# A change to a kernel

A Trainium2 kernel in raw Bass. Each change is traced through the code before it is run; then its result is given, and at the end why.

## The inputs

From the reference program:

~~~python
D_MODEL = 2048
BATCH = 1
SEQ = 256
DEPTH = 2
N_MIXERS = 2
GRID_W = 64
NORM_EPS = 1e-6
MLSTM_HEADS = 4
MLSTM_V_DIM = D_MODEL // MLSTM_HEADS
MLSTM_QK_DIM = MLSTM_V_DIM // 2
MLSTM_CHUNK = 128
MLSTM_F_BIAS_LO = 3.0
MLSTM_F_BIAS_HI = 6.0
MLSTM_IN = 2 * MLSTM_HEADS * MLSTM_QK_DIM + 2 * MLSTM_HEADS * MLSTM_V_DIM + 4 * MLSTM_HEADS
ATTN_HEAD_DIM = 128
ATTN_Q_HEADS = D_MODEL // ATTN_HEAD_DIM
ATTN_KV_HEADS = 4
ATTN_GROUPS = ATTN_Q_HEADS // ATTN_KV_HEADS
ATTN_Q_BLOCK = 128
ROPE_THETA = 10000.0
ATTN_IN = (ATTN_Q_HEADS + 2 * ATTN_KV_HEADS) * ATTN_HEAD_DIM
PEER_HEADS = 8
PEER_N_KEYS = 128
PEER_EXPERTS = PEER_N_KEYS ** 2
PEER_TOPK = 16
PEER_QUERY_DIM = 256
PEER_HALF = PEER_QUERY_DIM // 2
PEER_TOKEN_BLOCK = 128
PEER_V_SCALE = PEER_HEADS ** -0.5
kernel_name = "hybrid_mlstm_axialgqa_peer_encoder"
_drawn_inputs = setup_inputs
def setup_inputs(seed: int = 0) -> dict:
    key = jax.random.key(seed)
    ks = jax.random.split(key, 17)
    n_a = (DEPTH + N_MIXERS - 1) // N_MIXERS
    n_b = DEPTH // N_MIXERS
    f32 = jnp.float32
    nrm = lambda k, shape, scale: jax.random.normal(k, shape, f32) * scale
    gain = lambda k, shape: 1.0 + 0.05 * jax.random.normal(k, shape, f32)
    nq = ATTN_Q_HEADS * ATTN_HEAD_DIM
    f_bias = jnp.linspace(MLSTM_F_BIAS_LO, MLSTM_F_BIAS_HI, MLSTM_HEADS, dtype=f32)
    base = jnp.array([0.0, 1.0, 0.0, 1.0], f32)[:, None] * f_bias[None, :]
    return {
        'x': nrm(ks[0], (BATCH, SEQ, D_MODEL), 1.0),
        'ln_mix': gain(ks[1], (DEPTH, D_MODEL)),
        'ln_ffn': gain(ks[2], (DEPTH, D_MODEL)),
        'mlstm_w_in': nrm(ks[3], (n_a, D_MODEL, MLSTM_IN), D_MODEL ** -0.5),
        'mlstm_gate_bias': base[None] + nrm(ks[4], (n_a, 4, MLSTM_HEADS), 0.1),
        'mlstm_head_norm': gain(ks[5], (n_a, MLSTM_HEADS, MLSTM_V_DIM)),
        'mlstm_w_out': nrm(ks[6], (n_a, MLSTM_HEADS * MLSTM_V_DIM, D_MODEL), (MLSTM_HEADS * MLSTM_V_DIM) ** -0.5),
        'attn_w_in': nrm(ks[7], (n_b, D_MODEL, ATTN_IN), D_MODEL ** -0.5),
        'attn_q_norm': gain(ks[8], (n_b, ATTN_HEAD_DIM)),
        'attn_k_norm': gain(ks[9], (n_b, ATTN_HEAD_DIM)),
        'attn_w_out': nrm(ks[10], (n_b, nq, D_MODEL), nq ** -0.5),
        'peer_wq': nrm(ks[11], (DEPTH, D_MODEL, PEER_HEADS * PEER_QUERY_DIM), D_MODEL ** -0.5),
        'peer_k1': nrm(ks[12], (DEPTH, PEER_N_KEYS, PEER_HALF), PEER_HALF ** -0.5),
        'peer_k2': nrm(ks[13], (DEPTH, PEER_N_KEYS, PEER_HALF), PEER_HALF ** -0.5),
        'peer_u': nrm(ks[14], (DEPTH, PEER_EXPERTS, D_MODEL), D_MODEL ** -0.5),
        'peer_v': nrm(ks[15], (DEPTH, PEER_EXPERTS, D_MODEL), PEER_V_SCALE),
    }
def setup_inputs(seed=0):
    import zlib
    import numpy as np
    out = dict(_drawn_inputs(seed))
    spreads = {}
    factors = {'attn_q_norm': 4.857, 'attn_k_norm': 4.643}
    for name, (base, spread) in spreads.items():
        noise = np.random.default_rng([zlib.crc32(name.encode()), seed]).standard_normal(out[name].shape)
        drawn = base * np.exp(spread * noise) if base else spread * noise
        out[name] = __import__('jax').numpy.asarray(drawn.astype(out[name].dtype))
    for name, factor in factors.items():
        out[name] = (out[name] * factor).astype(out[name].dtype)
    return out
~~~

## The kernel

This version passes the check below. Parts that the changes do not touch are left out, as marked.

~~~python
import concourse.bass as bass
from concourse import mybir
from contextlib import ExitStack
import numpy as np
F32 = mybir.dt.float32
U32 = mybir.dt.uint32
ALU = mybir.AluOpType
ACT = mybir.ActivationFunctionType
AX = mybir.AxisListType
P = 128
GRID_W = 64
EPS = 1e-6
# ... lines 13 to 16 left out
C_ID, C_IOTA, C_POW = 0, 128, 144
# ... lines 18 to 25 left out
def constants():
# ... lines 27 to 33 left out
    for d in range(2):
        for b in range(2):
            t = (b * P + r)[:, None]
            seen = (s[None, :] <= t) if d == 0 else (s[None, :] >= t)
# ... lines 38 to 52 left out
class Steps:
    def __init__(self, eng, sem):
        self.eng, self.sem, self.n, self.loop = eng, sem, 0, 0
    def did(self, ins):
        self.n += 1
        ins.then_inc(self.sem, 1)
        return self.loop + self.n
    def need(self, count):
        self.eng.wait_ge(self.sem, count)
def trunk_kernel(nc, consts, x, ln_mix, ln_ffn, m_w_in, m_gate_bias, m_head_norm, m_w_out,
                 a_w_in, a_q_norm, a_k_norm, a_w_out, wq, k1T, k2T, u_tab, v_tab, out):
    D = x.shape[-1]
    KT = D // P
    NB = x.shape[1] // P
    T = NB * P
    M_HEADS, M_V = m_head_norm.shape[1:]
    M_QK = M_V // 2
    NQK, NV = M_HEADS * M_QK, M_HEADS * M_V
    DH = a_q_norm.shape[-1]
    A_HEADS = a_w_out.shape[1] // DH
    A_KV = (a_w_in.shape[2] // DH - A_HEADS) // 2
    HEADS = wq.shape[2] // (2 * P)
# ... lines 75 to 79 left out
    UNITS = NB * HEADS
    assert SLOT == D and NB == 2 and T == 256 and M_V == CH and DH == P
    with ExitStack() as ctx:
# ... lines 83 to 96 left out
        keysT = sb("keysT", 2 * P)
        qkgain = sb("qkgain", 2 * P)
        ident = const[:, C_ID:C_ID + P]
        tri = [shared[:, M_TRI + d * P:M_TRI + (d + 1) * P] for d in range(2)]
        ones = shared[:, M_ONES:M_ONES + P]
        iota = const[:, C_IOTA:C_IOTA + 16]
        xb = [x_sb[:, b * D:(b + 1) * D] for b in range(NB)]
        actT = actT_sb[:, :].rearrange("p (k t) -> p k t", t=T)
# ... lines 105 to 107 left out
        EXPERTS = u_tab.shape[1]
        u_rows, v_rows = (t.rearrange("l e d -> (l e) d") for t in (u_tab, v_tab))
        banks = [ctx.enter_context(nc.psum_tensor(f"bank{i}", [P, CH], F32)) for i in range(8)]
        acc, trb, mis = banks[0:4], banks[4:6], banks[6:8]
        consts_in, shared_in, gain_in = sem("consts_in"), sem("shared_in"), sem("gain_in")
        x_in = [sem("x_in0"), sem("x_in1")]
        keys_in, wg_in, qkg_in = sem("keys_in"), sem("wg_in"), sem("qkg_in")
# ... lines 115 to 126 left out
        h_full, h_out, msh_ready, rh_ready, h_ready = (sem(n) for n in ("h_full", "h_out", "msh_ready", "rh_ready", "h_ready"))
        sq_ready, msq_ready, rq_ready, qk_ready = (sem(n) for n in ("sq_ready", "msq_ready", "rq_ready", "qk_ready"))
        as_full, amax_ready, ap_ready, an_ready, o_full, o_out = (sem(n) for n in ("as_full", "amax_ready", "ap_ready", "an_ready", "o_full", "o_out"))
        wq_landed = [sem("wq_landed0"), sem("wq_landed1")]
        rq_full, rq_out, rt_full, rt_out, sc_full, sc_out = (sem(n) for n in ("rq_full", "rq_out", "rt_full", "rt_out", "sc_full", "sc_out"))
        top_ready, gexp_ready, idx_ready, idx_taken = (sem(n) for n in ("top_ready", "gexp_ready", "idx_ready", "idx_taken"))
# ... lines 133 to 141 left out
        m_h = mproj[:, :, 0:NV]
# ... lines 143 to 161 left out
        scores = arena[:, 2 * D:4 * D]
        scores_bh = scores.rearrange("p (b r) -> p b r", b=NB)
        wq_slot = [arena[:, (4 + i) * D:(5 + i) * D].rearrange("p (k n) -> p k n", n=2 * P) for i in range(2)]
# ... lines 165 to 170 left out
        q_nat, q_T, onehot = tile(2 * 2 * P), tile(2 * 2 * P), tile(512)
        scur, srep, cand, crep = tile(2 * P), tile(2 * P), tile(256), tile(256)
        t_val, t_idx, t_idf = tile(32), tile(32, U32), tile(32)
        c_top, c_pos, c_ab, sel_if = tile(16), tile(16, U32), tile(32, U32), tile(32)
        negmax, g_exp, g_sum, g_rec, gate_next, gate_cur = tile(1), tile(16), tile(1), tile(1), tile(16), tile(16)
        idx_next = sb("idx_next", 16, U32)
# ... lines 177 to 180 left out
        GR = {}
# ... lines 182 to 191 left out
        def wait_groups(eng, first, n):
            for par in range(2):
                last = max((g for g in range(first, first + n) if g % 2 == par), default=None)
                if last is not None:
                    eng.wait_ge(tr_out[par], last // 2 + 1)
# ... lines 197 to 202 left out
        def norm_dst(g):
# ... lines 204 to 214 left out
        def settle(eng):
            eng.sem_inc(waits_passed["pool" if eng is pool_engine[0] else "dve"], 1)
# ... lines 217 to 219 left out
        def _(sp):
# ... lines 221 to 226 left out
            def load_chunks(w, first, n, after=None):
                def load_pair(pair, after=None):
                    for par in range(2):
                        if par and after is not None:
                            after()
                        for j in range(4):
# ... lines 233 to 235 left out
                            sp.dma_start(ring[4 * par + j].rearrange("p (k n) -> p k n", n=CH),
                                         src.rearrange("(k p) n -> p k n", p=P)).then_inc(w_landed[4 * par + j], 16)
# ... lines 238 to 241 left out
            def load_queries(l):
                keys = [k1T, k2T]
                for i in range(2):
                    if l:
                        sp.wait_ge(sc_out, HEADS + 1)
                    sp.dma_start(keysT[:, i * P:(i + 1) * P], keys[i][l]).then_inc(keys_in, 16)
                half = D // 2
                def load(h):
                    for i in range(2):
                        sp.dma_start(wq_slot[i], wq[l, i * half:(i + 1) * half, bass.ds(h * (2 * P), 2 * P)]
                                     .rearrange("(k p) n -> p k n", p=P)).then_inc(wq_landed[i], 16)
                load(0)
                with sp.Fori(1, HEADS) as h:
                    sp.wait_ge(rq_full, h + (l * (HEADS + 1) + 1))
# ... lines 256 to 258 left out
            sp.wait_ge(h_ready, 8)
# ... lines 260 to 262 left out
            sp.wait_ge(u_used, NU + UNITS * TOPK)
            load_chunks(a_w_in[0], *W_CH["a_in"], after=lambda: sp.wait_ge(v_used, NVS + UNITS * TOPK))
            load_chunks(a_w_out[0], *W_CH["a_out"])
            sp.wait_ge(o_full, A_HEADS)
# ... lines 267 to 272 left out
        def _(pool):
# ... lines 274 to 278 left out
            def norm(s):
                for b in range(NB):
                    pool.wait_ge(ms_ready, 2 * s + b + 1)
                    rsqrt_of(rstd[:, b:b + 1], ms[:, b:b + 1], 1).then_inc(rstd_ready, 1)
            def gathers(l):
# ... lines 284 to 286 left out
                with pool.Fori(0, UNITS // 2) as pair:
                    for par in range(2):
                        gu = pair * 2 + (l * UNITS + par)
                        pool.wait_ge(idx_ready, gu + 1)
                        settle(pool)
                        nc.gpsimd.tensor_copy(idx_cur[par][:, :], idx_next[:, :]).then_inc(idx_taken, 1)
                        pool.wait_ge(idx_taken, gu + 1)
                        for k in range(TOPK):
                            pool.wait_ge(u_used, gu * TOPK + (k + 1))
# ... lines 296 to 300 left out
                            pool.wait_ge(v_used, gu * TOPK + (k + 1))
# ... lines 302 to 319 left out
        def _(act):
            st = Steps(act, act_done)
# ... lines 322 to 334 left out
            def copy_groups(name, b, dst):
                for g in range(4 * b, 4 * b + 4):
                    if (GR[name] + g) % 2 == 0:
                        copy_group(act, copy, GR[name] + g, dst(g))
            def project(dst, first, pair0, pair1, func=ACT.Copy):
                with act.Fori(pair0, pair1) as pair:
                    for par in range(2):
                        for b in range(NB):
                            if b == 0:
                                act.wait_ge(first_full, pair * 2 + (first + par + 1))
                            else:
                                act.wait_ge(w_used, pair * 8 + (8 + 4 * (first + par) + 4))
                            nc.scalar.activation(dst[:, b, bass.ds(pair * (2 * CH) + par * CH, CH)],
                                                 acc[2 * par + b][:, :], func).then_inc(acc_out, 1)
# ... lines 349 to 374 left out
            for i in range(8):
                act.wait_ge(h_full, i + 1)
                b, head = i // 4, i % 4
                nc.scalar.copy(m_h[:, b, head * M_V:(head + 1) * M_V], acc[i % 4][:, :]).then_inc(h_out, 1)
# ... lines 379 to 383 left out
            def peer(l):
                def router(h, blocks=slice(0, NB)):
                    n = h + (l * (HEADS + 1) + 1) if blocks != slice(0, 1) else l * (HEADS + 1)
                    lo, hi = blocks.start, blocks.stop
                    act.wait_ge(rq_full, n + 1)
                    nc.scalar.copy(q_nat[:, lo * 2 * P:hi * 2 * P], mis[0][:, lo * 2 * P:hi * 2 * P]).then_inc(rq_out, 1)
                    act.wait_ge(rt_full, n + 1)
                    q_t = [t.rearrange("p (s t) -> p s t", s=2)[:, :, lo * P:hi * P] for t in (q_T[:, :], trb[0][:, :])]
                    nc.scalar.copy(*q_t).then_inc(rt_out, 1)
                    act.wait_ge(sc_full, n + 1)
                    nc.scalar.copy(scores_bh[:, blocks, bass.ds(h * (2 * P), 2 * P)],
                                   mis[1][:, lo * 2 * P:hi * 2 * P].rearrange("p (b n) -> p b n", b=hi - lo)).then_inc(sc_out, 1)
                def gate_exp(gu):
                    act.wait_ge(top_ready, gu + 1)
                    nc.scalar.activation(g_exp[:, :], c_top[:, :], ACT.Exp, bias=negmax[:, :],
                                         accum_out=g_sum[:, :]).then_inc(gexp_ready, 1)
                def unit(gu, more, groups=GROUPS):
                    for j, (k0, k1) in enumerate(groups):
                        act.wait_ge(tanh_in, gu * 4 + (EXTRA * l + j + 1))
                        nc.scalar.activation(e_th[:, k0:k1], e_in[:, k0:k1], ACT.Tanh, scale=GELU_C).then_inc(tanh_out, 1)
                        act.wait_ge(w_ready, gu * 4 + (EXTRA * l + j + 5))
                        for k in range(k0, k1):
                            act.wait_ge(v_used, gu * TOPK + (k - 4 + NVS + 1))
                            nc.scalar.activation(diag[k % 4][:, :], ident, ACT.Copy,
                                                 scale=e_w[:, k:k + 1]).then_inc(diag_ready, 1)
                        if j == 1 and more:
                            gate_exp(gu + 1)
                def results(b):
                    act.wait_ge(v_used, NVS + (l * UNITS + (b + 1) * HEADS) * TOPK)
# ... lines 413 to 423 stand in the diff
                    act.wait_ge(xn_ready, 4)
                    load_gain(3)
                gate_exp(base)
                with act.Fori(0, HEADS - 1) as h:
                    router(h + 1)
                    unit(h + base, True)
                unit(base + HEADS - 1, True)
                results(0)
                if l == 0:
                    square(2, 0)
                with act.Fori(0, HEADS - 1) as h:
                    unit(h + (base + HEADS), True)
                unit(base + UNITS - 1, False, LAST_GROUPS)
                results(1)
            act.wait_ge(h_ready, 8)
            load_gain(2)
            peer(0)
            copy_groups("n2", 0, norm_dst)
# ... lines 442 to 445 left out
            for c in range(5):
                par = c % 2
# ... lines 448 to 466 left out
            for h in range(A_HEADS + 2):
# ... lines 468 to 479 left out
                if h >= 2:
                    act.wait_ge(o_full, h - 1)
                    nc.scalar.copy(actT[:, h - 2, :], acc[(h - 2) % 4][:, 0:T]).then_inc(o_out, 1)
            peer(1)
        @block.tensor
        def _(pe):
            mm, tp = nc.tensor.matmul, nc.tensor.transpose
# ... lines 487 to 489 left out
            def norm(s, name, b):
                pe.wait_ge(xn_ready, 2 * s + b + 1)
                transposes(name, xn[b], b)
            def transposes(name, src, b, ready=None):
                for q in range(4):
                    g = GR[name] + 4 * b + q
                    if ready is not None:
                        pe.wait_ge(ready, 4 * b + q + 1)
                    wait_bank(pe, g)
                    for i in range(4):
                        f = 4 * q + i
# ... lines 501 to 514 stand in the diff
                                    last = mm(acc[2 * par + b][:, :], actT[:, QK * j + k, b * P:(b + 1) * P],
                                              ring[4 * par + j][:, k * CH:(k + 1) * CH],
                                              start=(j == 0 and k == 0), stop=(j == 3 and k == QK - 1),
                                              skip_group_check=True)
                                if b == 1:
                                    last.then_inc(w_used, 1)
                            if b == 0:
                                last.then_inc(first_full, 1)
# ... lines 523 to 530 stand in the diff
            for b in range(NB):
                for k in range(KT):
                    last = mm(mis[0][:, b * 16:(b + 1) * 16], actT[:, k, b * P:(b + 1) * P],
                              w_gate[:, k * 16:(k + 1) * 16], start=(k == 0), stop=(k == KT - 1))
            last.then_inc(gates_full, 1)
            project(0, 0, 2)
            pe.wait_ge(shared_in, 16)
            pe.wait_ge(ls_ready, 1)
            for b in range(NB):
                for d in range(2):
                    o = mis[1][:, b * 8 + d * 4:b * 8 + d * 4 + 4]
                    both = b == (1 if d == 0 else 0)
                    last = mm(o, tri[d], gls[:, b * 8 + d * 4:b * 8 + d * 4 + 4], start=True, stop=not both)
# ... lines 544 to 578 left out
            for h in range(M_HEADS):
                wait_bank(pe, GR["pt"] + h)
                pe.wait_ge(p_ready, 2 * h + 2)
                for i in range(4):
                    s, b = i // 2, i % 2
                    last = tp(trb[(GR["pt"] + h) % 2][:, i * P:(i + 1) * P], m_D[:, 2 * h + b, s * P:(s + 1) * P], ident)
# ... lines 585 to 587 left out
            for i in range(8):
                b, head = i // 4, i % 4
                if i >= 4:
                    pe.wait_ge(h_out, i - 3)
                    pe.wait_ge(act_done, i - 3)
                for s in range(NB):
                    last = mm(acc[i % 4][:, :], m_PT[:, head, s, b * P:(b + 1) * P],
                              m_v[:, s, head * M_V:(head + 1) * M_V], start=(s == 0), stop=(s == NB - 1))
                last.then_inc(h_full, 1)
# ... lines 597 to 628 stand in the diff
                           skip_group_check=True)
                def unit(gu, end):
                    for k in range(TOPK):
                        pe.wait_ge(diag_ready, gu * TOPK + (k + 1))
                        pe.wait_ge(v_landed[k % NVS], gu * 32 + (16 * (k // NVS) + 16))
                        for n in range(4):
                            last = mm(acc[n][:, :], diag[k % 4][:, :], v_slot[k % NVS][:, n * CH:(n + 1) * CH],
# ... lines 636 to 650 stand in the diff
                seed(1)
                with pe.Fori(0, HEADS - 1) as h:
                    unit(h + (base + HEADS), False)
                unit(base + UNITS - 1, True)
            peer(0)
            norm(2, "n2", 0)
            pe.wait_ge(x_out, 4 * NB)
            project(16, 0, 3, second=lambda: norm(2, "n2", 1))
# ... lines 659 to 666 left out
            for g in range(8):
                wait_bank(pe, GR["aqT"] + g)
                for i in range(4):
                    h, b = 2 * g + i // 2, i % 2
                    last = tp(trb[(GR["aqT"] + g) % 2][:, i * P:(i + 1) * P], aproj[:, b, h * P:(h + 1) * P], ident)
# ... lines 672 to 674 left out
            def a_scores(h):
                if h >= 2:
                    pe.wait_ge(ap_ready, 2 * (h - 1))
                for b in range(NB):
                    last = mm(mis[h % 2][:, b * T:(b + 1) * T], actT[:, h, b * P:(b + 1) * P],
                              a_kT[:, h // (A_HEADS // A_KV), :], start=True, stop=True, skip_group_check=True)
                last.then_inc(as_full, 1)
# ... lines 682 to 687 stand in the diff
                    wait_bank(pe, g)
                    for i in range(4):
# ... lines 690 to 697 stand in the diff
                    if o >= 4:
                        pe.wait_ge(o_out, o - 3)
                    kv = o // (A_HEADS // A_KV)
                    for s in range(NB):
                        last = mm(acc[o % 4][:, 0:T], aproj[:, s, (A_HEADS + A_KV + kv) * P:(A_HEADS + A_KV + kv + 1) * P],
# ... lines 703 to 709 stand in the diff
            v = nc.vector
            st = Steps(dve, dve_done)
            did, need = st.did, st.need
            copy = v.tensor_copy
            dve.sem_inc(u_used, NU)
            dve.sem_inc(w_ready, 4)
            def norm(s, b, gain_no):
                dve.wait_ge(ssq_ready, 2 * s + b + 1)
                v.tensor_scalar(ms[:, b:b + 1], ssq[:, b:b + 1], 1.0 / D, EPS, ALU.mult, ALU.add).then_inc(ms_ready, 1)
                dve.wait_ge(rstd_ready, 2 * s + b + 1)
                dve.wait_ge(gain_in, 16 * (gain_no + 1))
                v.scalar_tensor_tensor(out=xn[b], in0=xb[b], scalar=rstd[:, b:b + 1], in1=gain[:, :],
                                       op0=ALU.mult, op1=ALU.mult).then_inc(xn_ready, 1)
            def copy_groups(name, groups, dst):
# ... lines 724 to 730 stand in the diff
                            dve.wait_ge(first_full, first + c + 1)
                        else:
# ... lines 733 to 740 stand in the diff
            copy_groups("n0", range(8), norm_dst)
            dve.wait_ge(gates_full, 1)
            dve.wait_ge(wg_in, 32)
            n = did(v.tensor_tensor(g_sb[:, :].rearrange("p (b g) -> p b g", b=NB),
                                    mis[0][:, 0:32].rearrange("p (b g) -> p b g", b=NB),
                                    bias[:, :].unsqueeze(1).to_broadcast([P, NB, 16]), ALU.add))
# ... lines 747 to 751 left out
            v.scalar_tensor_tensor(out=w4(gf), in0=g_f, scalar=-1.0, in1=g_f, op0=ALU.mult, op1=ALU.max).then_inc(exp_in, 1)
# ... lines 753 to 764 left out
            v.scalar_tensor_tensor(out=gls[:, :], in0=gp[:, 0:16], scalar=-2.0, in1=gd[:, 0:16],
                                   op0=ALU.mult, op1=ALU.add).then_inc(ls_ready, 1)
            dve.wait_ge(cum_full, 1)
            did(v.tensor_copy(gB[:, :], mis[1][:, 0:16]))
            v.tensor_tensor(w4(ga), g_i, w4(mis[1]), ALU.subtract).then_inc(a_ready, 1)
# ... lines 770 to 785 left out
            for i in range(8):
                head, b = i // 2, i % 2
                dve.wait_ge(s_full, i + 1)
                for d in range(2):
                    k = (d * M_HEADS + head) * 2 + b
                    dve.wait_ge(decay_ready, k + 1)
                    v.tensor_tensor_reduce(m_D[:, k, :], mis[i % 2][:, 0:T], m_D[:, k, :], M_QK ** -0.5, 0.0,
                                           ALU.mult, ALU.add, m_den[:, k:k + 1]).then_inc(s_used, 1)
# ... lines 794 to 801 left out
            for i in range(8):
                need(st.n - 7 + i)
                v.scalar_tensor_tensor(out=m_D[:, i, :], in0=m_D[:, 8 + i, :], scalar=m_rr[:, 8 + i:9 + i],
                                       in1=m_D[:, i, :], op0=ALU.mult, op1=ALU.add).then_inc(p_ready, 1)
# ... lines 806 to 812 left out
            gated = st.n
            for b in range(NB):
                dve.wait_ge(act_done, 4 * b + 4)
                c = slice(4 * b, 4 * b + 4)
                v.tensor_scalar(h_ms[:, c], h_ssq[:, c], 1.0 / M_V, EPS, ALU.mult, ALU.add).then_inc(msh_ready, 1)
                dve.wait_ge(h_out, 4 * b + 4)
                dve.wait_ge(rh_ready, b + 1)
                need(gated)
                for head in range(M_HEADS):
                    at = m_h[:, b, head * M_V:(head + 1) * M_V]
                    i = 4 * b + head
                    v.scalar_tensor_tensor(out=at, in0=at, scalar=h_r[:, i:i + 1],
# ... lines 825 to 897 stand in the diff
                    dve.wait_ge(w_ready, gu * 4 + (EXTRA * l + 4))
                    did(v.tensor_copy(gate_cur[:, :], gate_next[:, :]))
                    def dot(k):
                        dve.wait_ge(u_landed[k % NU], gu * 64 + (16 * (k // NU) + 16))
                        v.tensor_tensor_reduce(u_slot[k % NU], u_slot[k % NU], xn[b], 1.0, 0.0, ALU.mult, ALU.add,
                                               dots[:, k:k + 1]).then_inc(u_used, 1)
                    def pre(k0, k1):
                        c = slice(k0, k1)
                        dve.wait_ge(u_used, gu * TOPK + (NU + k1))
                        need(did(v.tensor_tensor(e_x2[:, c], dots[:, c], dots[:, c], ALU.mult)))
                        need(did(v.tensor_scalar(e_t[:, c], e_x2[:, c], GELU_A, 1.0, ALU.mult, ALU.add)))
                        v.tensor_tensor(e_in[:, c], e_t[:, c], dots[:, c], ALU.mult).then_inc(tanh_in, 1)
                    def post(j):
                        c = slice(*groups[j])
                        dve.wait_ge(tanh_out, gu * 4 + (EXTRA * l + j + 1))
                        need(did(v.scalar_tensor_tensor(out=e_p[:, c], in0=e_th[:, c], scalar=1.0, in1=dots[:, c],
                                                        op0=ALU.add, op1=ALU.mult)))
                        v.scalar_tensor_tensor(out=e_w[:, c], in0=e_p[:, c], scalar=0.5, in1=gate_cur[:, c],
                                               op0=ALU.mult, op1=ALU.mult).then_inc(w_ready, 1)
                    begun = {k0: j for j, (k0, k1) in enumerate(groups)}
                    ended = {k1: j for j, (k0, k1) in enumerate(groups)}
                    for k in range(TOPK):
# ... lines 920 to 922 left out
                            post(begun[k] - 1)
                        if k + 1 in ended:
                            j = ended[k + 1]
                            pre(*groups[j])
                            if single:
                                if groups[j - 1][1] - groups[j - 1][0] > 1:
# ... lines 929 to 944 stand in the diff
                    st.loop = h * UNIT_STEPS
                    unit(0, h + base, (h + (base + 1), h + 1, h + (seen + 2)))
                    assert st.n - at == UNIT_STEPS, st.n - at
                st.loop = 0
                st.n = at + UNIT_STEPS * (HEADS - 1)
                unit(0, base + HEADS - 1, (base + HEADS, HEADS, seen + HEADS))
                with dve.Fori(0, HEADS - 1) as h:
                    at = st.n
                    st.loop = h * UNIT_STEPS
                    unit(1, h + (base + HEADS), (h + (base + HEADS + 1), h + (HEADS + 1), seen + HEADS))
                    assert st.n - at == UNIT_STEPS, st.n - at
                st.loop = 0
# ... lines 957 to 965 left out
            for c in range(5):
                par = c % 2
                dve.wait_ge(sq_ready, 2 * c + 2)
                need(did(v.tensor_reduce(q_ssq[:, :], a_sq.rearrange("p (h d) -> p h d", d=DH), AX.X, ALU.add)))
                v.tensor_scalar(q_ms[:, :], q_ssq[:, :], 1.0 / DH, EPS, ALU.mult, ALU.add).then_inc(msq_ready, 1)
# ... lines 971 to 973 left out
                for b in range(NB):
                    v.tensor_tensor(a_y[:, b], acc[2 * par + b][:, :].rearrange("p (h d) -> p h d", d=DH),
                                    q_r[:, b * HC:(b + 1) * HC].unsqueeze(2).to_broadcast([P, HC, DH]),
                                    ALU.mult).then_inc(acc_out, 1)
# ... lines 978 to 990 left out
                for b in range(NB):
                    need(s0 + 2 + 3 * (b + 1))
                    v.tensor_tensor(aproj[:, b, c * CH:(c + 1) * CH].rearrange("p (h d) -> p h d", d=DH),
                                    a_t1[:, b], a_t2[:, b], ALU.add).then_inc(qk_ready, 1)
# ... lines 995 to 1000 left out
            def maxima(h):
# ... lines 1002 to 1005 left out
                v.tensor_scalar(a_nmx[:, c], a_mx[:, c], -1.0, None, ALU.mult).then_inc(amax_ready, 1)
            maxima(0)
            for h in range(A_HEADS + 1):
                if h + 1 < A_HEADS:
                    maxima(h + 1)
                if h < A_HEADS:
                    c = slice(2 * (h % 2), 2 * (h % 2) + 2)
                    dve.wait_ge(ap_ready, 2 * h + 2)
                    need(did(v.reciprocal(a_rs[:, c], a_sum[:, c])))
                    for b in range(NB):
                        v.tensor_scalar(a_P[h % 2][:, b, :], a_P[h % 2][:, b, :],
                                        a_rs[:, 2 * (h % 2) + b:2 * (h % 2) + b + 1], None, ALU.mult).then_inc(an_ready, 1)
                if h >= 1 and (GR["apt"] + h - 1) % 2:
# ... lines 1019 to 1025 stand in the diff
def kernel(**inputs):
    import numpy as _np
    import concourse.bacc as _bacc
    from concourse import mybir as _mybir
    from concourse.bass_utils import run_bass_kernel_spmd as _run
    nc = _bacc.Bacc("TRN2", target_bir_lowering=False, num_devices=1)
    arrays, args = {}, []
    for name in ["consts"] + _INS:
# ... lines 1034 to 1041 left out
        args.append(nc.dram_tensor(f"in_{name}_dram", a.shape, _mybir.dt.from_np(a.dtype), kind="ExternalInput").ap())
    shape = _np.asarray(inputs["x"]).shape
    args.append(nc.dram_tensor("out_dram", shape, _mybir.dt.float32, kind="ExternalOutput").ap())
# ... lines 1045 to 1047 left out
~~~

## The check

Each version is built for the chip and then run in the instruction-level simulator with its race detector on. The run must end, and the outputs must be finite and agree with the reference within bounds. A version can fail by a data race, a semaphore race, a deadlock, NaN or inf, wrong values, a read of memory that it has not written, or a refusal by the build. The simulator fills memory that was never written with NaN and refuses most reads of bytes that still belong to an earlier tile.

## Change 1, to the kernel above

~~~diff
--- before.py
+++ after.py
@@ -413,11 +413,11 @@
                     for n in range(4):
                         nc.scalar.copy(xb[b][:, n * CH:(n + 1) * CH], acc[n][:, :]).then_inc(x_out, 1)
                 base = l * UNITS
-                name = "n1" if l == 0 else "n3"
+                name = f"n{2 * l + 1}"
                 square(2 * l + 1, 0)
                 copy_groups(name, 0, norm_dst)
+                router(0, slice(0, 1))
                 square(2 * l + 1, 1)
-                router(0, slice(0, 1))
                 copy_groups(name, 1, norm_dst)
                 router(0, slice(1, 2))
                 if l == 0:
@@ -501,14 +501,16 @@
                         last = tp(trb[g % 2][:, i * P:(i + 1) * P], src[:, f * P:(f + 1) * P], ident)
                     last.then_inc(tr_full[g % 2], 1)
                 wait_groups(pe, GR[name] + 4 * b, 4)
-            def project(first, pair0, pair1, second=None):
-                def products(pair, second=None):
+            def project(first, pair0, pair1, second=None, within=None):
+                def products(pair, second=None, within=None):
                     for par in range(2):
                         for b in range(NB):
                             if par == 0 and b == 1 and second is not None:
                                 second()
                             pe.wait_ge(acc_out, pair * 4 + (2 * (first + par) + b + 1))
                             for j in range(4):
+                                if par == 1 and b == 1 and j == 2 and within is not None:
+                                    within()
                                 if b == 0:
                                     pe.wait_ge(w_landed[4 * par + j], pair * 16 + (16 * (first // 2) + 16))
                                 for k in range(QK):
@@ -523,8 +525,41 @@
                 if second is not None:
                     products(pair0, second)
                     pair0 = pair0 + 1
-                with pe.Fori(pair0, pair1) as pair:
-                    products(pair)
+                if within is not None:
+                    pair1 = pair1 - 1
+                if pair0 < pair1:
+                    with pe.Fori(pair0, pair1) as pair:
+                        products(pair)
+                if within is not None:
+                    products(pair1, None, within)
+            def router(l, h, blocks=(0, 1)):
+                n = h + (l * (HEADS + 1) + 1) if blocks != (0,) else l * (HEADS + 1)
+                for i in range(2):
+                    pe.wait_ge(wq_landed[i], h * 16 + (l * HEADS * 16 + 16))
+                for b in blocks:
+                    for k in range(KT):
+                        last = mm(mis[0][:, b * 2 * P:(b + 1) * 2 * P], actT[:, k, b * P:(b + 1) * P],
+                                  wq_slot[k // 8][:, k % 8, :], start=(k == 0), stop=(k == KT - 1),
+                                  skip_group_check=True)
+                last.then_inc(rq_full, 1)
+                pe.wait_ge(rq_out, n + 1)
+                for side in range(2):
+                    for b in blocks:
+                        i = 2 * side + b
+                        last = tp(trb[0][:, i * P:(i + 1) * P],
+                                  q_nat[:, (2 * b + side) * P:(2 * b + side + 1) * P], ident)
+                last.then_inc(rt_full, 1)
+                pe.wait_ge(rt_out, n + 1)
+                for b in blocks:
+                    for side in range(2):
+                        i = 2 * b + side
+                        last = mm(mis[1][:, i * P:(i + 1) * P], q_T[:, (2 * side + b) * P:(2 * side + b + 1) * P],
+                                  keysT[:, side * P:(side + 1) * P], start=True, stop=True, skip_group_check=True)
+                last.then_inc(sc_full, 1)
+            def next_first(l):
+                pe.wait_ge(keys_in, 32 * (l + 1))
+                norm(2 * l + 1, f"n{2 * l + 1}", 0)
+                router(l, 0, (0,))
             for b in range(NB):
                 norm(0, "n0", b)
             pe.wait_ge(wg_in, 32)
@@ -597,32 +632,8 @@
             transposes("h", m_h[:, 0], 0, h_ready)
             pe.wait_ge(h_out, 8)
             pe.wait_ge(act_done, 8)
-            project(12, 0, 2, second=lambda: transposes("h", m_h[:, 1], 1, h_ready))
+            project(12, 0, 2, second=lambda: transposes("h", m_h[:, 1], 1, h_ready), within=lambda: next_first(0))
             def peer(l):
-                def router(h, blocks=(0, 1)):
-                    n = h + (l * (HEADS + 1) + 1) if blocks != (0,) else l * (HEADS + 1)
-                    for i in range(2):
-                        pe.wait_ge(wq_landed[i], h * 16 + (l * HEADS * 16 + 16))
-                    for b in blocks:
-                        for k in range(KT):
-                            last = mm(mis[0][:, b * 2 * P:(b + 1) * 2 * P], actT[:, k, b * P:(b + 1) * P],
-                                      wq_slot[k // 8][:, k % 8, :], start=(k == 0), stop=(k == KT - 1),
-                                      skip_group_check=True)
-                    last.then_inc(rq_full, 1)
-                    pe.wait_ge(rq_out, n + 1)
-                    for side in range(2):
-                        for b in blocks:
-                            i = 2 * side + b
-                            last = tp(trb[0][:, i * P:(i + 1) * P],
-                                      q_nat[:, (2 * b + side) * P:(2 * b + side + 1) * P], ident)
-                    last.then_inc(rt_full, 1)
-                    pe.wait_ge(rt_out, n + 1)
-                    for b in blocks:
-                        for side in range(2):
-                            i = 2 * b + side
-                            last = mm(mis[1][:, i * P:(i + 1) * P], q_T[:, (2 * side + b) * P:(2 * side + b + 1) * P],
-                                      keysT[:, side * P:(side + 1) * P], start=True, stop=True, skip_group_check=True)
-                    last.then_inc(sc_full, 1)
                 def seed(b):
                     for n in range(4):
                         mm(acc[n][:, :], ident, xb[b][:, n * CH:(n + 1) * CH], start=True, stop=False,
@@ -636,15 +647,11 @@
                                       start=False, stop=end and k == TOPK - 1, skip_group_check=True)
                         last.then_inc(v_used, 1)
                 base = l * UNITS
-                pe.wait_ge(keys_in, 32 * (l + 1))
-                stage, name = (1, "n1") if l == 0 else (3, "n3")
-                norm(stage, name, 0)
-                router(0, (0,))
-                norm(stage, name, 1)
-                router(0, (1,))
+                norm(2 * l + 1, f"n{2 * l + 1}", 1)
+                router(l, 0, (1,))
                 seed(0)
                 with pe.Fori(0, HEADS - 1) as h:
-                    router(h + 1)
+                    router(l, h + 1)
                     unit(h + base, False)
                 unit(base + HEADS - 1, True)
                 pe.wait_ge(x_out, 4 * (NB * l + 1))
@@ -682,6 +689,8 @@
             a_scores(0)
             a_scores(1)
             for h in range(A_HEADS + 1):
+                if h + 2 < A_HEADS:
+                    a_scores(h + 2)
                 if h < A_HEADS:
                     g = GR["apt"] + h
                     pe.wait_ge(an_ready, 2 * h + 2)
@@ -690,8 +699,6 @@
                         s, b = i // 2, i % 2
                         last = tp(trb[g % 2][:, i * P:(i + 1) * P], a_P[h % 2][:, b, s * P:(s + 1) * P], ident)
                     last.then_inc(tr_full[g % 2], 1)
-                    if h + 2 < A_HEADS:
-                        a_scores(h + 2)
                 if h >= 1:
                     o = h - 1
                     wait_groups(pe, GR["apt"] + o, 1)
@@ -703,7 +710,7 @@
                                   a_PT[o % 2][:, s, :], start=(s == 0), stop=(s == NB - 1))
                     last.then_inc(o_full, 1)
             pe.wait_ge(o_out, A_HEADS)
-            project(22, 0, 2)
+            project(22, 0, 2, within=lambda: next_first(1))
             peer(1)
         @block.vector
         def _(dve):
@@ -724,7 +731,69 @@
                 for g in groups:
                     if (GR[name] + g) % 2:
                         copy_group(dve, copy, GR[name] + g, dst(g))
-            def add_output(first, stage, gain_no):
+            def topk(l, gu, su, heads_seen):
+                dve.wait_ge(sc_out, heads_seen)
+                n = did(v.tensor_copy(scur[:, :], scores[:, bass.ds(su * (2 * P), 2 * P)]))
+                need(n)
+                S = [scur[:, i * P:(i + 1) * P] for i in range(2)]
+                R = [srep[:, i * P:(i + 1) * P] for i in range(2)]
+                V8 = [[t_val[:, i * 16 + 8 * r:i * 16 + 8 * r + 8] for r in range(2)] for i in range(2)]
+                I8 = [[t_idx[:, i * 16 + 8 * r:i * 16 + 8 * r + 8] for r in range(2)] for i in range(2)]
+                settle(dve)
+                a = [did(v.max(V8[i][0], S[i])) for i in range(2)]
+                c = []
+                for i in range(2):
+                    need(a[i])
+                    settle(dve)
+                    c.append(did(v.match_replace(R[i], V8[i][0], S[i], -3e38)))
+                for i in range(2):
+                    did(v.max_index(I8[i][0], V8[i][0], S[i]))
+                e = []
+                for i in range(2):
+                    need(c[i])
+                    settle(dve)
+                    e.append(did(v.max(V8[i][1], R[i])))
+                for i in range(2):
+                    need(e[i])
+                    settle(dve)
+                    did(v.max_index(I8[i][1], V8[i][1], R[i]))
+                m = st.n
+                n = did(v.tensor_tensor(cand[:, :].rearrange("p (a b) -> p a b", a=16),
+                                        t_val[:, 0:16].unsqueeze(2).to_broadcast([P, 16, 16]),
+                                        t_val[:, 16:32].unsqueeze(1).to_broadcast([P, 16, 16]), ALU.add))
+                need(st.loop + m)
+                did(v.tensor_copy(t_idf[:, 0:16], t_idx[:, 0:16]))
+                did(v.tensor_scalar(t_idf[:, 16:32], t_idx[:, 16:32], float(l * EXPERTS), None, ALU.add))
+                need(n)
+                settle(dve)
+                need(did(v.max(c_top[:, 0:8], cand[:, :])))
+                did(v.tensor_scalar(negmax[:, :], c_top[:, 0:1], -1.0, None, ALU.mult))
+                n = did(v.match_replace(crep[:, :], c_top[:, 0:8], cand[:, :], -3e38))
+                did(v.max_index(c_pos[:, 0:8], c_top[:, 0:8], cand[:, :]))
+                need(n)
+                settle(dve)
+                v.max(c_top[:, 8:16], crep[:, :]).then_inc(top_ready, 1)
+                dve.wait_ge(top_ready, gu + 1)
+                settle(dve)
+                need(did(v.max_index(c_pos[:, 8:16], c_top[:, 8:16], crep[:, :])))
+                did(v.tensor_scalar(c_ab[:, 0:16], c_pos[:, :], 4, None, ALU.logical_shift_right))
+                need(did(v.tensor_scalar(c_ab[:, 16:32], c_pos[:, :], 15, None, ALU.bitwise_and)))
+                oh = onehot[:, :].rearrange("p (j a) -> p j a", a=16)
+                need(did(v.tensor_tensor(oh, c_ab[:, :].unsqueeze(2).to_broadcast([P, 32, 16]),
+                                         iota.unsqueeze(1).to_broadcast([P, 32, 16]), ALU.is_equal)))
+                oh4 = onehot[:, :].rearrange("p (s j a) -> p s j a", s=2, a=16)
+                ids = t_idf[:, :].rearrange("p (s a) -> p s a", s=2).unsqueeze(2).to_broadcast([P, 2, 16, 16])
+                need(did(v.tensor_tensor(oh4, oh4, ids, ALU.mult)))
+                need(did(v.tensor_reduce(sel_if[:, :], oh, AX.X, ALU.add)))
+                if not isinstance(gu, int) or gu > 0:
+                    dve.wait_ge(idx_taken, gu)
+                v.scalar_tensor_tensor(out=idx_next[:, :], in0=sel_if[:, 0:16], scalar=float(P),
+                                       in1=sel_if[:, 16:32], op0=ALU.mult, op1=ALU.add).then_inc(idx_ready, 1)
+                dve.wait_ge(gexp_ready, gu + 1)
+                need(did(v.reciprocal(g_rec[:, :], g_sum[:, :])))
+                did(v.tensor_scalar(gate_next[:, :], g_exp[:, :], g_rec[:, :], None, ALU.mult))
+            def add_output(first, l):
+                stage, gain_no = 2 * l + 1, 2 * l + 2
                 for c in range(4):
                     for b in range(NB):
                         if b == 0:
@@ -733,8 +802,11 @@
                             dve.wait_ge(w_used, 8 + 4 * (first + c) + 4)
                         at = xb[b][:, c * CH:(c + 1) * CH]
                         v.tensor_tensor(at, acc[2 * (c % 2) + b][:, :], at, ALU.add).then_inc(acc_out, 1)
+                        if c == 3:
+                            norm(stage, b, gain_no)
+                            copy_groups(f"n{stage}", range(4 * b, 4 * b + 4), norm_dst)
                         if c == 3 and b == 0:
-                            norm(stage, 0, gain_no)
+                            topk(l, l * UNITS, 0, l * (HEADS + 1) + 1)
             dve.wait_ge(consts_in, 16)
             for b in range(NB):
                 norm(0, b, 0)
@@ -825,73 +897,8 @@
                                            in1=m_o[:, b, head * M_V:(head + 1) * M_V],
                                            op0=ALU.mult, op1=ALU.mult).then_inc(h_ready, 1)
                 copy_groups("h", range(4 * b, 4 * b + 4), norm_dst)
-            add_output(12, 1, 2)
+            add_output(12, 0)
             def peer(l):
-                def topk(gu, su, heads_seen, between=(None, None)):
-                    dve.wait_ge(sc_out, heads_seen)
-                    n = did(v.tensor_copy(scur[:, :], scores[:, bass.ds(su * (2 * P), 2 * P)]))
-                    need(n)
-                    S = [scur[:, i * P:(i + 1) * P] for i in range(2)]
-                    R = [srep[:, i * P:(i + 1) * P] for i in range(2)]
-                    V8 = [[t_val[:, i * 16 + 8 * r:i * 16 + 8 * r + 8] for r in range(2)] for i in range(2)]
-                    I8 = [[t_idx[:, i * 16 + 8 * r:i * 16 + 8 * r + 8] for r in range(2)] for i in range(2)]
-                    settle(dve)
-                    a = [did(v.max(V8[i][0], S[i])) for i in range(2)]
-                    c = []
-                    for i in range(2):
-                        need(a[i])
-                        settle(dve)
-                        c.append(did(v.match_replace(R[i], V8[i][0], S[i], -3e38)))
-                    for i in range(2):
-                        did(v.max_index(I8[i][0], V8[i][0], S[i]))
-                    e = []
-                    if between[0] is not None:
-                        between[0]()
-                    for i in range(2):
-                        need(c[i])
-                        settle(dve)
-                        e.append(did(v.max(V8[i][1], R[i])))
-                    for i in range(2):
-                        need(e[i])
-                        settle(dve)
-                        did(v.max_index(I8[i][1], V8[i][1], R[i]))
-                    m = st.n
-                    n = did(v.tensor_tensor(cand[:, :].rearrange("p (a b) -> p a b", a=16),
-                                            t_val[:, 0:16].unsqueeze(2).to_broadcast([P, 16, 16]),
-                                            t_val[:, 16:32].unsqueeze(1).to_broadcast([P, 16, 16]), ALU.add))
-                    need(st.loop + m)
-                    did(v.tensor_copy(t_idf[:, 0:16], t_idx[:, 0:16]))
-                    did(v.tensor_scalar(t_idf[:, 16:32], t_idx[:, 16:32], float(l * EXPERTS), None, ALU.add))
-                    need(n)
-                    settle(dve)
-                    need(did(v.max(c_top[:, 0:8], cand[:, :])))
-                    did(v.tensor_scalar(negmax[:, :], c_top[:, 0:1], -1.0, None, ALU.mult))
-                    n = did(v.match_replace(crep[:, :], c_top[:, 0:8], cand[:, :], -3e38))
-                    did(v.max_index(c_pos[:, 0:8], c_top[:, 0:8], cand[:, :]))
-                    need(n)
-                    settle(dve)
-                    v.max(c_top[:, 8:16], crep[:, :]).then_inc(top_ready, 1)
-                    dve.wait_ge(top_ready, gu + 1)
-                    settle(dve)
-                    need(did(v.max_index(c_pos[:, 8:16], c_top[:, 8:16], crep[:, :])))
-                    did(v.tensor_scalar(c_ab[:, 0:16], c_pos[:, :], 4, None, ALU.logical_shift_right))
-                    need(did(v.tensor_scalar(c_ab[:, 16:32], c_pos[:, :], 15, None, ALU.bitwise_and)))
-                    oh = onehot[:, :].rearrange("p (j a) -> p j a", a=16)
-                    need(did(v.tensor_tensor(oh, c_ab[:, :].unsqueeze(2).to_broadcast([P, 32, 16]),
-                                             iota.unsqueeze(1).to_broadcast([P, 32, 16]), ALU.is_equal)))
-                    if between[1] is not None:
-                        between[1]()
-                    oh4 = onehot[:, :].rearrange("p (s j a) -> p s j a", s=2, a=16)
-                    ids = t_idf[:, :].rearrange("p (s a) -> p s a", s=2).unsqueeze(2).to_broadcast([P, 2, 16, 16])
-                    need(did(v.tensor_tensor(oh4, oh4, ids, ALU.mult)))
-                    need(did(v.tensor_reduce(sel_if[:, :], oh, AX.X, ALU.add)))
-                    if not isinstance(gu, int) or gu > 0:
-                        dve.wait_ge(idx_taken, gu)
-                    v.scalar_tensor_tensor(out=idx_next[:, :], in0=sel_if[:, 0:16], scalar=float(P),
-                                           in1=sel_if[:, 16:32], op0=ALU.mult, op1=ALU.add).then_inc(idx_ready, 1)
-                    dve.wait_ge(gexp_ready, gu + 1)
-                    need(did(v.reciprocal(g_rec[:, :], g_sum[:, :])))
-                    did(v.tensor_scalar(gate_next[:, :], g_exp[:, :], g_rec[:, :], None, ALU.mult))
                 def unit(b, gu, nxt, groups=GROUPS):
                     start = st.loop + st.n
                     need(start)
@@ -929,16 +936,11 @@
                                     post(j - 1)
                                 post(j)
                         if k == 8 and nxt:
-                            topk(*nxt)
+                            topk(l, *nxt)
                     if not single:
                         post(len(groups) - 1)
                 base = l * UNITS
-                stage, name, gain_no = (1, "n1", 2) if l == 0 else (3, "n3", 4)
                 seen = l * (HEADS + 1) + 1
-                copy_groups(name, range(0, 4), norm_dst)
-                norm(stage, 1, gain_no)
-                odd = [g for g in range(4, 8) if (GR[name] + g) % 2]
-                topk(base, 0, seen, [lambda g=g: copy_groups(name, [g], norm_dst) for g in odd])
                 UNIT_STEPS = 39
                 with dve.Fori(0, HEADS - 1) as h:
                     at = st.n
@@ -1019,7 +1021,7 @@
                     if h >= 3:
                         dve.wait_ge(o_full, h - 2)
                     copy_group(dve, copy, GR["apt"] + h - 1, a_PT[(h - 1) % 2])
-            add_output(22, 3, 4)
+            add_output(22, 1)
             peer(1)
 _INS = ["x", "ln_mix", "ln_ffn", "mlstm_w_in", "mlstm_gate_bias", "mlstm_head_norm", "mlstm_w_out", "attn_w_in",
         "attn_q_norm", "attn_k_norm", "attn_w_out", "peer_wq", "peer_k1", "peer_k2", "peer_u", "peer_v"]
~~~

### Trace

1. The hunks in order.
 - ACT `peer`: the name is built by f-string. `router(0, slice(0, 1))` moves ahead of `square(2 * l + 1, 1)`. It touches mis[0], trb[0], mis[1], q_nat, q_T, scores, and rq/rt/sc semaphores.
 - PE `project`: gains `within`, called at par 1, b 1, j 2 of the last pair; that pair is peeled from the Fori.
 - PE `router` and `next_first` are lifted out of `peer`; `router` takes `l`.
 - PE `project(12, ...)` gets `within=next_first(0)`, and `peer` loses its norm and router of block 0.
 - PE attention: `a_scores(h + 2)` moves to the head of the iteration (mis[h % 2], as_full).
 - PE `project(22, ...)` gets `within=next_first(1)`.
 - DVE: `topk` is lifted out, takes `l` and loses `between`.
 - DVE `add_output`: at c 3, each block now does norm and copy_groups, and block 0 is followed by `topk(l, l * UNITS, 0, l * (HEADS + 1) + 1)`. The matching prologue of DVE `peer` is removed.

2. Trips of `project`. For `project(12, 0, 2, second, within)`: `products(0, second)` runs, pair0 becomes 1, pair1 becomes 1, the Fori is skipped, and `products(1, None, within)` follows. For `project(22, 0, 2, within)`: pair1 becomes 1, `Fori(0, 1)` runs pair 0, then pair 1 is peeled. For `project(16, 0, 3, second)`: pair 0 is peeled, then Fori(1, 3). No pair is lost or repeated. The waits are arithmetic on `pair`, so a Python int fits.

3. Can `within` overwrite operands of the open projection? It runs with acc[3] holding j 0 and 1 of block 1. The remaining products read `actT[:, QK * j + k, P:2P]`. The n1 groups 0 to 3 are the block 0 half, so their destination by the names is columns 0:P; `norm_dst` itself is left out. The last block 0 readers are counted by `last.then_inc(first_full, 1)`, which precedes `within` on PE. The DVE add that feeds the norm waits on that first_full. The router writes mis[0], mis[1] and trb[0], none of which is acc[3], so its `start=True` clears no bits of acc[3]. This closes on the bank lists `acc, trb, mis = banks[0:4], banks[4:6], banks[6:8]`.

4. Is PE fed inside `within` at l = 0? `next_first(0)` waits keys_in 32, then xn_ready 2*1+0+1 = 3. DVE at c 3, b 0 waits first_full 12+3+1 = 16, which PE has already signalled. It adds and calls `norm(1, 0, 2)`, which waits ssq_ready 3 (ACT `square(1, 0)`), rstd_ready 3 (pool) and gain_in 48 (ACT `load_gain(2)`, before `peer(0)`). Then xn_ready reaches 3. PE transposes, DVE copies the odd groups in `copy_groups("n1", range(0, 4))`, and ACT copies the even ones in `copy_groups(name, 0, norm_dst)`. `wait_groups` then passes.

5. Does the early block 0 router complete? PE `router(0, 0, (0,))` has n = 0 and signals rq_full 1. ACT's moved `router(0, slice(0, 1))` waits rq_full 1, rt_full 1 and sc_full 1, and answers with rq_out, rt_out and sc_out, each 1. With the old ACT order, `square(1, 1)` would have stood in front; the move lets this part go through. PE then finishes j 2 and 3 of acc[3] and signals w_used. The SP loads of keys and of the first query weights after `sp.wait_ge(h_ready, 8)` are left out, but nothing in the change delays h_ready.

6. DVE after its block 0 copies: `topk(0, 0, 0, 1)` stands inside the b loop at c 3, b 0. `dve.wait_ge(sc_out, 1)` passes by step 5. The max rounds run and `top_ready` reaches 1. The idx_taken wait is skipped, since gu is the int 0. idx_ready becomes 1. Next is `dve.wait_ge(gexp_ready, gu + 1)`, that is gexp_ready at least 1. Who raises it?

7. The only printed increment of gexp_ready is in ACT `gate_exp`. Its first call is `gate_exp(base)`. In ACT program order after the moved router come `square(1, 1)`, `copy_groups(name, 1, norm_dst)`, `router(0, slice(1, 2))`, then for l = 0 `act.wait_ge(xn_ready, 4)` and `load_gain(3)`, and only then `gate_exp(base)`. The diff leaves `gate_exp(base)` there.

8. Can ACT get through those lines while DVE waits? `act.wait_ge(xn_ready, 4)` needs the fourth xn_ready increment. The increments are norm 0 blocks 0 and 1 (1, 2), norm 1 block 0 (3) and norm 1 block 1 (4). The fourth is issued in `add_output` at c 3, b 1, through `norm(stage, b, gain_no)`, which DVE reaches only after `topk` returns. ACT's `copy_groups(name, 1, ...)` is blocked for the same reason: PE `norm(1, "n1", 1)` waits xn_ready 4 before transposing block 1. `router(0, slice(1, 2))` waits rq_full 2, which PE sends after that same norm.

9. The cycle is therefore: DVE waits for gexp_ready 1; ACT can raise it only after xn_ready 4 (and, sooner, after block 1 transposes); xn_ready 4 comes from DVE after the wait. PE is stopped on xn_ready 4 as well. Does another engine break it? The pool's norm for block 1 waits ms_ready 4, also issued by DVE in `norm(1, 1, 2)`. Printed seeds on DVE are only `dve.sem_inc(u_used, NU)` and `dve.sem_inc(w_ready, 4)`; neither feeds this wait. The removed form put `norm(stage, 1, gain_no)` ahead of `topk` and emptied the odd block 1 groups through `between` before its gexp wait, so no cycle existed there. The cycle holds on every schedule.

10. The same cycle at l = 1: gexp_ready 17 with HEADS = 8 and UNITS = 16, while ACT stands at the copies of n3 block 1. It is never reached.

11. Attention hunk: `a_scores(h + 2)` at iteration h waits `ap_ready, 2 * (h + 1)`, so for h = 0 both blocks of head 0 have been exponentiated and mis[0] is free. ap_ready does not wait on the later transposes of head h. At h = 14 and 15 the guard `h + 2 < A_HEADS` is false with 16 heads. Nothing blocks or overwrites here.

12. Could anything fail earlier? In `topk`, names and shapes match the removed body, and `st.loop` is 0 at the call, so `need(st.loop + m)` is right. `UNIT_STEPS` counts only unit steps. The block 0 score slice that `topk` reads is `scores[:, 0:256]`, written by ACT before sc_out 1. The tile offsets behind scur and the others are left out, so overlap with live mLSTM tiles cannot be settled. The m_h block 1 transposes finish in pair 0 of the projection, before the router writes scores.

13. Weighing: the operands, banks and counters of the moved work hold up. The certain fault is in the order on DVE: the first `topk` waits for the gate exponential before DVE has produced the block 1 norm that ACT needs to reach that exponential. It is met in layer 0, near the end of the mLSTM output projection, with DVE, ACT and PE all stopped. The forecast is a deadlock.

Verdict before the run: it deadlocks (chance of passing: 3 in 100).

### Result

The version deadlocked.

~~~text
DeadlockException: Deadlock detected!
simulate(): machine quiescent with 17 timeline(s) still parked — deadlock:
  core 0 I-1523: parked on SemWait { wait: SyncWait { sync_type: semaphore, id: 128, ant_name: Some("acc_out"), wait_mode: sem_ge_imm, wait_value: Some(36), wait_reg: None }, receive_overhead_ns: 8 }
  core 0 I-3262: parked on SemWait { wait: SyncWait { sync_type: semaphore, id: 113, ant_name: Some("xn_ready"), wait_mode: sem_ge_imm, wait_value: Some(4), wait_reg: None }, receive_overhead_ns: 12 }
  core 0 I-442: parked on SemWait { wait: SyncWait { sync_type: semaphore, id: 111, ant_name: Some("ms_ready"), wait_mode: sem_ge_imm, wait_value: Some(4), wait_reg: None }, receive_overhead_ns: 35 }
  core 0 I-5403: parked on SemWait { wait: SyncWait { sync_type: semaphore, id: 167, ant_name: Some("gexp_ready"), wait_mode: sem_ge_imm, wait_value: Some(1), wait_reg: None }, receive_overhead_ns: 7 }
[cut]
~~~

## Trying a fix

Step 9 found this cycle. DVE's gexp_ready 1, pool's ms_ready 4 and PE's xn_ready 4 match; acc_out 36 is likely ACT's, inside square(1, 1). Hence gate_exp(base) belongs before that square. This one move serves both layers and keeps the early topk.

~~~diff
--- before.py
+++ after.py
@@ -418,4 +418,5 @@
                 copy_groups(name, 0, norm_dst)
                 router(0, slice(0, 1))
+                gate_exp(base)
                 square(2 * l + 1, 1)
                 copy_groups(name, 1, norm_dst)
@@ -424,5 +425,4 @@
                     act.wait_ge(xn_ready, 4)
                     load_gain(3)
-                gate_exp(base)
                 with act.Fori(0, HEADS - 1) as h:
                     router(h + 1)
~~~

ACT now waits only for top_ready base + 1, which DVE raises from the block 0 scores, so topk can return and issue norm block 1. The number of gexp_ready increments is unchanged, and layer 1 gets the same order. The remaining risk is that an early topk or router tile overlaps something still live in a left-out layout, or a race that the deadlock hid. A pass is likely. Chance of passing: 84 in 100.

The patched version passed the check.

The passing run confirms that the cycle is gone and that no other fault is found in either layer; the patched version was not run on a chip. The patch cures the fault, as the early `topk` and `within` stay. On ACT, block 1's square now stands behind top_ready, but its input is added by DVE only after `topk` anyway. Placing the acc_out wait in that square is a guess at left-out lines. No other printed place needs mending.

## Why change 1 failed

A wait may move ahead of other work on its engine only if the increments that the wait needs can be reached without that work, directly or through other engines. The rule follows from each engine passing its waits in program order. Before the change, `topk` stood after `norm(stage, 1, gain_no)`, and its `between` calls emptied the odd block 1 groups before the wait on gexp_ready.

A chip would hang too: the code orders these waits in a cycle, and the Trainium skill's page on debugging hangs names unsatisfiable semaphore waits as a cause.

The trace in hindsight. The forecast was right, and steps 6 to 9 decided it. The recounted values hold: first_full 16, gain_in 48, and for layer 1 gexp_ready 17.

Step 10's "ACT stands at the copies of n3 block 1" rested on the left-out `square`; the message suggests that ACT stops earlier, at `square`. Layer 1 was not reached in the failing version. Step 11 rested on left-out ACT attention lines, and step 12 left tile overlap open. The patched version keeps both the attention order and the early block 0 work, so the simulator accepts them. No second fault was shown.

To carry over. When a block with a wait is moved earlier on one engine, find the producers of the increments that it needs and check, in each producer's own program order, that nothing before those increments needs, directly or through another engine, work now standing after the moved wait.
